# A change to a kernel

A Trainium2 kernel in raw Bass. Each change is traced through the code before it is run; then its result is given, and at the end why.

## The inputs

From the reference program:

~~~python
D_MODEL = 1024
BATCH = 1
SEQ = 1024
DEPTH = 1
D_MIX = D_MODEL
ATTN_HEADS = 8
HEAD_DIM = 64
D_ATTN = ATTN_HEADS * HEAD_DIM
D_CONV = D_MIX - D_ATTN
CONV_GROUPS = 8
CONV_K = 31
DILATED_PATTERNS = ((128, 1), (512, 4), (2048, 16))
BLK = 128
D_FF = 2816
D_IN = 3 * D_ATTN + 2 * D_CONV
EPS = 1e-6
kernel_name = "hybrid_dilated_attn_conformer_conv_macaron"
_drawn_inputs = setup_inputs
def setup_inputs(seed: int = 0) -> dict:
    key = jax.random.key(seed)
    ks = jax.random.split(key, 20)
    L = DEPTH
    def nrm(k, shape, scale):
        return jax.random.normal(k, shape, jnp.float32) * scale
    def gain(k, shape):
        return 1.0 + 0.02 * jax.random.normal(k, shape, jnp.float32)
    return {
        "x": jax.random.normal(ks[0], (BATCH, SEQ, D_MODEL), jnp.float32),
        "ffn1_norm": gain(ks[1], (L, D_MODEL)),
        "ffn1_w_gate": nrm(ks[2], (L, D_MODEL, D_FF), D_MODEL ** -0.5),
        "ffn1_w_up": nrm(ks[3], (L, D_MODEL, D_FF), D_MODEL ** -0.5),
        "ffn1_w_down": nrm(ks[4], (L, D_FF, D_MODEL), D_FF ** -0.5),
        "mix_norm": gain(ks[5], (L, D_MODEL)),
        "w_in": nrm(ks[6], (L, D_MODEL, D_IN), D_MODEL ** -0.5),
        "q_norm": gain(ks[7], (L, HEAD_DIM)),
        "k_norm": gain(ks[8], (L, HEAD_DIM)),
        "conv_w": nrm(ks[9], (L, CONV_K, D_CONV), CONV_K ** -0.5),
        "conv_b": nrm(ks[10], (L, D_CONV), 0.02),
        "conv_ln_g": gain(ks[11], (L, D_CONV)),
        "conv_ln_b": nrm(ks[12], (L, D_CONV), 0.02),
        "w_out": nrm(ks[13], (L, D_MIX, D_MODEL), D_MIX ** -0.5),
        "ffn2_norm": gain(ks[14], (L, D_MODEL)),
        "ffn2_w_gate": nrm(ks[15], (L, D_MODEL, D_FF), D_MODEL ** -0.5),
        "ffn2_w_up": nrm(ks[16], (L, D_MODEL, D_FF), D_MODEL ** -0.5),
        "ffn2_w_down": nrm(ks[17], (L, D_FF, D_MODEL), D_FF ** -0.5),
    }
def setup_inputs(seed=0):
    import zlib
    import numpy as np
    out = dict(_drawn_inputs(seed))
    spreads = {}
    factors = {'ffn1_norm': 6.081,
     'mix_norm': 5.854,
     'q_norm': 8.0,
     'k_norm': 8.0,
     'conv_b': 29.312,
     'conv_ln_g': 47.432,
     'conv_ln_b': 56.912,
     'ffn2_norm': 7.826}
    for name, (base, spread) in spreads.items():
        noise = np.random.default_rng([zlib.crc32(name.encode()), seed]).standard_normal(out[name].shape)
        drawn = base * np.exp(spread * noise) if base else spread * noise
        out[name] = __import__('jax').numpy.asarray(drawn.astype(out[name].dtype))
    for name, factor in factors.items():
        out[name] = (out[name] * factor).astype(out[name].dtype)
    return out
~~~

## The kernel

This version passes the check below. Parts that the changes do not touch are left out, as marked.

~~~python
import concourse.bass as bass
from concourse import mybir
from contextlib import ExitStack
F32 = mybir.dt.float32
F32R = mybir.dt.float32r
ALU = mybir.AluOpType
ACT = mybir.ActivationFunctionType
ds = bass.ds
P = 128
D = 1024
SEQ = 1024
DT = D // P
# ... lines 13 to 16 left out
HEADS, DH = 8, 64
PAIRS = HEADS // 2
TAPS = 31
EPS = 1e-6
NEG = -1e30
SLOTS = 6
UNIT = 1024
U_FFN1 = 0
U_PROJ = U_FFN1 + 6 * CHUNKS
U_V = U_PROJ + 4 * PAIRS
U_WO = U_V + 4
U_FFN2 = U_WO + DT
UNITS = U_FFN2 + 6 * CHUNKS + 4
FILL = {"ffn1": 0, "proj": CHUNKS, "v": CHUNKS + 4, "wo": CHUNKS + 5, "ffn2": CHUNKS + 7}
# ... lines 31 to 36 stand in the diff
C_LG = C_CB + 4
C_LB = C_LG + 4
# ... lines 39 to 45 stand in the diff
        def sb(name, shape, dt):
            return ctx.enter_context(nc.sbuf_tensor(name, shape, dt))
        def sem(name):
            return ctx.enter_context(nc.semaphore(name))
        xh = sb("xh", [P, 8, SEQ], F32R)
        xl = sb("xl", [P, 8, SEQ], F32R)
        h = sb("h", [P, 8, SEQ], F32)
        wraw = sb("wraw", [P, 2, UNIT], F32)
        wh = sb("wh", [P, SLOTS, UNIT], F32R)
        wl = sb("wl", [P, SLOTS, UNIT], F32R)
        ah = sb("ah", [P, 2, SEQ], F32R)
        al = sb("al", [P, 2, SEQ], F32R)
        y = sb("y", [P, 4, SEQ], F32)
# ... lines 59 to 70 stand in the diff
        rowinv = sb("rowinv", [P, 32], F32)
        ps = ctx.enter_context(nc.psum_tensor("ps", [P, 8, 512], F32))
        def flat(buf, first, n):
            return buf[:, first:, :].rearrange("p a n -> p (a n)")[:, 0:n]
        def th(t):
            return slice(t * HALF, (t + 1) * HALF)
        scores = [wraw[:, 0, :], wraw[:, 1, :], flat(tmp, 0, 1024), flat(rt, 0, 1024)]
        table = flat(rt, 2, 1024)
        v_hi = [flat(ah, 0, 2048), flat(al, 0, 2048)]
        v_lo = [flat(wh, 4, 2048), flat(wl, 4, 2048)]
        VEH, VOH, VEL, VOL = (wh[:, k, :] for k in range(4))
        pt_hi = [wl[:, 0, :], wl[:, 2, :]]
        pt_lo = [wl[:, 1, :], wl[:, 3, :]]
        eps_ready = sem("eps_ready")
        x_in = [[sem(f"x_in{t}_{d}") for d in range(4)] for t in range(2)]
        c_in = sem("c_in")
# ... lines 87 to 89 left out
        done = [[sem(f"done{s}_{t}") for t in range(2)] for s in range(4)]
        down_last = sem("down_last")
        gbank = [sem(f"gbank{t}") for t in range(2)]
        ubank = [sem(f"ubank{t}") for t in range(2)]
        a_hi = [sem(f"a_hi{t}") for t in range(2)]
        a_lo = [sem(f"a_lo{t}") for t in range(2)]
        down = sem("down")
# ... lines 97 to 116 stand in the diff
        st_hi = sem("st_hi")
        st_lo = sem("st_lo")
        st_in = [sem(f"st_in{b}") for b in range(2)]
        carried = sem("carried")
        s_rdy = sem("s_rdy")
        x_rdy = sem("x_rdy")
# ... lines 123 to 126 left out
        pth_rdy = sem("pth_rdy")
        ptl_rdy = sem("ptl_rdy")
        pv_rdy = sem("pv_rdy")
        o_rdy = sem("o_rdy")
        mix_hi = sem("mix_hi")
        mix_lo = sem("mix_lo")
        h_back = sem("h_back")
# ... lines 134 to 142 stand in the diff
        def _(sp):
# ... lines 144 to 160 stand in the diff
            def ffn_loads(ph, first):
                f0, f45 = FILL[ph], FILL45[ph]
                with sp.Fori(0, CHUNKS) as i:
                    for s in (4, 5):
                        sp.wait_ge(w_lo[s - 2], i + (f0 + 1))
                        load_unit(i * 6 + (first + s), s % 2)
                    for s in range(4):
                        if s < 2:
                            sp.wait_ge(w_lo[s + 4], i + (f45 + 1))
# ... lines 170 to 172 left out
            def four_loads(ph, steps, first):
                f0 = FILL[ph]
                with sp.Fori(0, steps) as i:
                    for s in range(4):
                        sp.wait_ge(w_lo[(s + 2) % 4], i + (f0 + (1 if s < 2 else 2)))
                        load_unit(i * 4 + (first + 4 + s), s % 2)
            ffn_loads("ffn1", U_FFN1)
            for t in range(2):
# ... lines 181 to 187 stand in the diff
            with sp.Fori(0, 2) as it:
                for b in range(2):
                    sp.wait_ge(st_lo, it * 4 + (2 * b + 2))
                    k0 = 4 * b
                    qh, ql, kh = xl[:, k0, :], xl[:, k0 + 1, :], xl[:, k0 + 2, :]
                    lo, hi = slice(0, DH), slice(DH, P)
                    for dst, src in (
                        (xh[lo, k0, :], qh[lo, :]), (xh[hi, k0, :], ql[lo, :]),
# ... lines 196 to 229 left out
                            pool.tensor_tensor(acc, tmp[:, 0, :], tmp[:, 1, :], ALU.add).then_inc(m["acc"], 1)
                        else:
                            pool.wait_ge(m["acc"], 7 * t + d - 1)
                            pool.tensor_tensor(acc, acc, tmp[:, d % 2, :], ALU.add).then_inc(m["acc"], 1)
# ... lines 234 to 242 left out
        def _(act):
            def norm_squares(ph):
                m = norms[ph]
                for t in range(2):
                    for d in range(DT):
                        if ph == "ffn1":
                            act.wait_ge(x_in[t][d // 2], 16)
                        elif ph == "proj":
# ... lines 251 to 253 left out
                        q = 8 * t + d
                        if q >= 2:
                            act.wait_ge(m["acc"], 7 * t + d - 2 if d > 2 else (7 * t + 1 if d == 2 else 7 * t))
# ... lines 257 to 267 stand in the diff
                f0, f45, b0 = FILL[ph], FILL45[ph], BANKUSE[ph]
                u0 = {"ffn1": U_FFN1, "ffn2": U_FFN2}[ph]
                with act.Fori(0, CHUNKS) as i:
                    for f in range(2):
                        for t in range(2):
                            n = 2 * f + t
                            act.wait_ge(done[2 * f][t], i + (f0 + 1))
                            act.wait_ge(ubank[t], i * 2 + (b0 + f + 1))
# ... lines 276 to 300 left out
            f0, b0 = FILL["proj"], BANKUSE["proj"]
            act.wait_ge(spilled, 32)
            with act.Fori(0, PAIRS) as i:
                for t in range(2):
                    act.wait_ge(done[0][t], i + (f0 + 1))
                    act.wait_ge(ubank[t], i * 2 + (b0 + 1))
                    nc.scalar.activation(tmp[:, t, :], ps[:, 2 * t, :], ACT.Sigmoid).then_inc(gbank[t], 1)
                for s in (0, 1):
                    act.wait_ge(done[s][1], i + (f0 + 1))
                    act.wait_ge(raw_in[s % 2], i * 32 + 16 * ((U_PROJ + 4 + s) // 2 + 1))
                    nc.scalar.activation(wh[:, s, :], wraw[:, s % 2, :], ACT.Copy).then_inc(w_hi[s], 1)
# ... lines 312 to 358 stand in the diff
                    for which, dst in ((0, 0), (1, 2)):
                        src = h[:, ds(it * 4 + (2 * b + which), 1), :].rearrange("p a n -> p (a n)")
                        nc.scalar.activation(xl[:, 4 * b + dst, :], src, ACT.Copy).then_inc(st_hi, 1)
                def probs_hi(n):
                    b, i, e = unit(n)
                    nk = (i + 1) * P
# ... lines 365 to 371 stand in the diff
                    constants_there(act)
# ... lines 373 to 389 stand in the diff
                act.dma_start(wraw[:, s, :], stream[U_WO + s, :, :]).then_inc(raw_in[s], 16)
            def wo_unit(s):
                act.wait_ge(raw_in[s % 2], 16 * ((U_WO + s) // 2 + 1))
                nc.scalar.activation(wh[:, s, :], wraw[:, s % 2, :], ACT.Copy).then_inc(w_hi[s], 1)
            def mix(m):
                act.wait_ge(o_rdy, 32)
                src = h[:, 2 * m, :] if m < 4 else y[:, m - 4, :]
                nc.scalar.activation(xh[:, m, :], src, ACT.Copy).then_inc(mix_hi, 1)
# ... lines 398 to 407 left out
            with act.Fori(0, 2) as i:
                for s in range(4):
                    act.wait_ge(done[s][1], i + (f0 + 1))
                    act.wait_ge(raw_in[s % 2], i * 32 + 16 * ((U_WO + 4 + s) // 2 + 1))
                    nc.scalar.activation(wh[:, s, :], wraw[:, s % 2, :], ACT.Copy).then_inc(w_hi[s], 1)
            norm_squares("ffn2")
            norm_rest("ffn2")
            ffn("ffn2")
        @block.vector
        def _(dve):
            def lo_part(s, value):
                dve.wait_ge(w_hi[s], value)
# ... lines 420 to 434 stand in the diff
            def ffn(ph):
                f0, f45, b0, d0 = FILL[ph], FILL45[ph], BANKUSE[ph], DUSE[ph]
                with dve.Fori(0, CHUNKS) as i:
                    def gated(f, t):
                        dve.wait_ge(gbank[t], i * 2 + (b0 + f + 2))
                        dve.wait_ge(done[2 * f + 1][t], i + (f0 + 1))
                        nc.vector.tensor_tensor(tmp[:, 2 + t, :], tmp[:, t, :], ps[:, 2 * t + 1, :], ALU.mult).then_inc(ubank[t], 1)
# ... lines 442 to 461 left out
                    for q in range(16):
                        add_down(q)
# ... lines 464 to 474 stand in the diff
            ffn("ffn1")
            norm("proj")
            f0, b0 = FILL["proj"], BANKUSE["proj"]
# ... lines 478 to 483 stand in the diff
                    nc.vector.tensor_tensor(glu[:, TAPS - 1 + t * HALF:TAPS - 1 + (t + 1) * HALF], tmp[:, t, :], ps[:, 2 * t + 1, :],
                                            ALU.mult).then_inc(ubank[t], 1)
                lo_part(0, i + (f0 + 2))
                lo_part(1, i + (f0 + 2))
                ytile = y[:, ds(i, 1), :].rearrange("p a n -> p (a n)")
                for k in range(TAPS):
                    if k == 0:
                        dve.wait_ge(ubank[1], i * 2 + (b0 + 2))
# ... lines 492 to 531 stand in the diff
                    for which, hi_at, lo_at in ((0, 0, 1), (1, 2, 3)):
                        dve.wait_ge(st_hi, it * 4 + (2 * b + which + 1))
                        src = h[:, ds(it * 4 + (2 * b + which), 1), :].rearrange("p a n -> p (a n)")
                        nc.vector.tensor_tensor(xl[:, 4 * b + lo_at, :], src, xl[:, 4 * b + hi_at, :].bitcast(F32),
                                                ALU.subtract).then_inc(st_lo, 1)
# ... lines 537 to 546 stand in the diff
                    nk = (i + 1) * P
# ... lines 548 to 570 stand in the diff
                nc.vector.tensor_tensor(xl[:, m, :], src, xh[:, m, :].bitcast(F32), ALU.subtract).then_inc(mix_lo, 1)
            f0 = FILL["wo"]
            for m in range(DT):
# ... lines 574 to 579 left out
            with dve.Fori(0, 2) as i:
                for s in range(4):
                    for t in range(2):
                        dve.wait_ge(done[s][t], i + (f0 + 1))
                        dve.wait_ge(h_back, 16 * DT)
                        tile = h[:, ds(i * 4 + s, 1), th(t)].rearrange("p a n -> p (a n)")
                        nc.vector.tensor_tensor(tile, ps[:, 4 + (2 * s + t) % 4, :], tile, ALU.add).then_inc(wobank, 1)
                    lo_part(s, i + (f0 + 2))
            norm("ffn2")
            ffn("ffn2")
        @block.tensor
        def _(pe):
            def three(out, lhs_hi, lhs_lo, rhs_hi, rhs_lo, start, stop):
# ... lines 593 to 603 stand in the diff
                        pe.wait_ge(ready, d + 1)
                    c = slice(d * P, (d + 1) * P)
                    mm = three(ps[:, bank, :], wh[:, s, c], wl[:, s, c], xh[:, d, th(t)], xl[:, d, th(t)], d == 0, d == DT - 1)
                return mm
            def ffn(ph):
                f0, f45, b0, d0 = FILL[ph], FILL45[ph], BANKUSE[ph], DUSE[ph]
                b_ffn = {"ffn1": 0, "ffn2": 2 * CHUNKS}[ph]
                with pe.Fori(0, CHUNKS) as i:
                    for f in range(2):
                        for t in range(2):
                            ready = norms[ph][f"lo{t}"] if f == 0 else None
# ... lines 615 to 622 left out
                    for q in range(16):
# ... lines 624 to 631 left out
                        for f in range(2):
                            mm = three(ps[:, 4 + q % 4, :], wh[:, 4 + f, c], wl[:, 4 + f, c], ah[:, f, th(t)], al[:, f, th(t)], f == 0, f == 1)
                        mm.then_inc(down_last if q == 15 else down, 1)
            for t in range(2):
                pe.sem_inc(gbank[t], 1)
# ... lines 637 to 643 stand in the diff
            f0, b0 = FILL["proj"], BANKUSE["proj"]
            with pe.Fori(0, PAIRS) as i:
                for part in range(2):
                    for t in range(2):
                        ready = norms["proj"][f"lo{t}"] if part == 0 else None
                        pe.wait_ge(gbank[t], i * 2 + (b0 + part + 1))
                        if t == 0:
                            pe.wait_ge(w_lo[2 * part], i + (f0 + 1))
                        column(2 * t, 2 * part, t, ready).then_inc(done[2 * part][t], 1)
                        pe.wait_ge(ubank[t], i * 2 + (b0 + part + 1))
# ... lines 654 to 711 stand in the diff
                    b, i, e = unit(n)
                    m = n // 2
                    if n % 16 == 0:
                        pe.wait_ge(vs_in, it * 256 + 128 * (b + 1))
                    pe.wait_ge(ptl_rdy, it * NU + (n + 1))
                    if e == 1 and m >= 2:
                        pe.wait_ge(o_rdy, it * 16 + (m - 1))
                    vh, vl = (VOH, VOL) if e else (VEH, VEL)
                    for j in range(i + 1):
                        c = slice(j * P, (j + 1) * P)
                        mm = three(ps[:, 6 + m % 2, 0:P], vh[:, c], vl[:, c], pt_hi[n % 2][:, c], pt_lo[n % 2][:, c],
# ... lines 723 to 735 stand in the diff
                for s in range(4):
                    pe.wait_ge(w_lo[s], i + (f0 + 1))
                    for t in range(2):
                        pe.wait_ge(wobank, i * 8 + (2 * s + t + 1))
                        ready = mix_lo if s == 0 and t == 0 else None
                        column(4 + (2 * s + t) % 4, s, t, ready).then_inc(done[s][t], 1)
            norm_stats("ffn2")
            ffn("ffn2")
def kernel(**inputs):
# ... lines 745 to 761 left out
    units += [np.zeros((P, UNIT), np.float32)] * 4
    def tiles(v):
        return v.reshape(-1, P).T
    smalls = np.concatenate([
        tiles(w["ffn1_norm"][0]), tiles(w["mix_norm"][0]), tiles(w["ffn2_norm"][0]),
        w["conv_w"][0].reshape(TAPS, 4, P).transpose(2, 1, 0).reshape(P, 4 * TAPS),
# ... lines 768 to 774 stand in the diff
    table = np.where(count > 0, -np.log(np.maximum(count, 1)), -NEG).astype(np.float32)
    arrays = {
# ... lines 777 to 785 stand in the diff
    arrays = {f"in_{k}": np.ascontiguousarray(v) for k, v in arrays.items()}
    nc = bacc.Bacc("TRN2", target_bir_lowering=False, num_devices=1)
    args = [nc.dram_tensor(k, a.shape, mybir.dt.from_np(a.dtype), kind="ExternalInput").ap() for k, a in arrays.items()]
    args.append(nc.dram_tensor("outT", (P, DT, SEQ), F32, kind="ExternalOutput").ap())
    build(nc, *args)
    r = run_bass_kernel_spmd(nc, [arrays], core_ids=[0])
    out = r.results[0]["outT"]
    return out.transpose(1, 0, 2).reshape(D, SEQ).T.reshape(1, SEQ, D)
~~~

## The check

Each version is built for the chip and then run in the instruction-level simulator with its race detector on. The run must end, and the outputs must be finite and agree with the reference within bounds. A version can fail by a data race, a semaphore race, a deadlock, NaN or inf, wrong values, a read of memory that it has not written, or a refusal by the build. The simulator fills memory that was never written with NaN and refuses most reads of bytes that still belong to an earlier tile.

## Change 1, to the kernel above

~~~diff
--- before.py
+++ after.py
@@ -31,6 +31,7 @@
 FILL45 = {"ffn1": 0, "ffn2": CHUNKS}
 BANKUSE = {"ffn1": 0, "proj": 2 * CHUNKS, "ffn2": 2 * CHUNKS + 2 * PAIRS}
 DUSE = {"ffn1": 0, "ffn2": 16 * CHUNKS}
+AHEAD = {"ffn1": 4, "proj": 2, "ffn2": 2}
 C_G = {"ffn1": 0, "proj": 8, "ffn2": 16}
 C_CW = 24
 C_CB = C_CW + 4 * TAPS
@@ -39,7 +40,7 @@
 C_QG = C_LB + 4
 C_KG = C_QG + 1
 C_N = C_KG + 1
-def build(nc, xT, stream, smalls, ones_mean, ones_head, ones_conv, ident_in, table_in, outT):
+def build(nc, xT, stream, smalls, cols_in, ident_in, table_in, outT):
     h_spill = nc.dram_tensor("h_spill", (P, DT * SEQ), F32).ap()
     ctx = ExitStack()
     with ctx:
@@ -59,12 +60,11 @@
         glu = sb("glu", [P, TAPS - 1 + SEQ], F32)
         tmp = sb("tmp", [P, 4, HALF], F32)
         rt = sb("rt", [P, 4, HALF], F32)
+        sm = sb("sm", [P, 160], F32)
         consts = sb("consts", [P, C_N], F32)
         eps_col = sb("eps_col", [P, 2], F32)
         negqg = sb("negqg", [P, 1], F32)
-        om = sb("om", [P, P], F32)
-        oh = sb("oh", [P, P], F32)
-        oc = sb("oc", [P, P], F32)
+        cols = sb("cols", [P, 4], F32)
         ident = sb("ident", [P, P], F32)
         negmax = sb("negmax", [P, 32], F32)
         rowsum = sb("rowsum", [P, 32], F32)
@@ -97,20 +97,23 @@
         dbank = sem("dbank")
         norms = {}
         for ph in ("ffn1", "proj", "ffn2"):
-            norms[ph] = {k: sem(f"{ph}_{k}") for k in ("sq", "acc", "stat", "root", "inv", "xn", "hi", "lo0", "lo1")}
+            norms[ph] = {k: sem(f"{ph}_{k}") for k in ("sq", "acc", "stat", "root", "inv", "spread", "scale", "xn", "hi", "lo0", "lo1")}
         spilled = sem("spilled")
         glu_zero = sem("glu_zero")
         tapc = sem("tapc")
         qk_sq = sem("qk_sq")
         qk_stat = sem("qk_stat")
-        qk_rt = sem("qk_rt")
+        qk_rooted = sem("qk_rooted")
         qk_inv = sem("qk_inv")
+        qk_spread = sem("qk_spread")
+        qk_scale = sem("qk_scale")
         qk_n = sem("qk_n")
         qg_neg = sem("qg_neg")
         v_ready = sem("v_ready")
         v_h = sem("v_h")
         v_l = sem("v_l")
-        ln = {k: sem(f"ln_{k}") for k in ("mean", "cent", "sq", "var", "root", "inv", "scaled", "out")}
+        ln = {k: sem(f"ln_{k}") for k in ("mean", "copied", "spread", "m", "cent", "sq", "var", "root", "inv", "vspread",
+                                          "v", "scaled", "out")}
         tab_in = sem("tab_in")
         v_zero = sem("v_zero")
         vs_in = sem("vs_in")
@@ -134,9 +137,10 @@
         wobank = sem("wobank")
         stored = sem("stored")
         def constants_there(eng):
-            eng.wait_ge(c_in, 80)
+            eng.wait_ge(c_in, 48)
         block = ctx.enter_context(nc.Block())
         NU = 32
+        LAG = 3
         def unit(n):
             return n // 16, (n % 16) // 2, 1 - n % 2
         @block.sync
@@ -144,17 +148,15 @@
             def load_unit(n, r):
                 src = stream[ds(n, 1), :, :].rearrange("a p n -> p (a n)")
                 sp.dma_start(wraw[:, r, :], src).then_inc(raw_in[r], 16)
-            sp.dma_start(om[:, :], ones_mean).then_inc(c_in, 16)
+            sp.dma_start(cols[:, :], cols_in).then_inc(c_in, 16)
             sp.dma_start(consts[:, :], smalls).then_inc(c_in, 16)
+            sp.dma_start(ident[:, :], ident_in).then_inc(c_in, 16)
             for t in range(2):
                 for d in range(0, DT, 2):
                     sp.dma_start(h[:, d:d + 2, th(t)], xT[:, d:d + 2, th(t)]).then_inc(x_in[t][d // 2], 16)
                 if t == 0:
                     for s in range(2):
                         load_unit(s, s)
-            sp.dma_start(oh[:, :], ones_head).then_inc(c_in, 16)
-            sp.dma_start(oc[:, :], ones_conv).then_inc(c_in, 16)
-            sp.dma_start(ident[:, :], ident_in).then_inc(c_in, 16)
             for s in range(2, 4):
                 sp.wait_ge(w_lo[s - 2], 1)
                 load_unit(s, s % 2)
@@ -181,7 +183,7 @@
                 sp.wait_ge(dbank, 4 + 16 * (CHUNKS - 1) + 8 * (t + 1))
                 sp.dma_start(h_spill.rearrange("p (d n) -> p d n", d=DT)[:, :, th(t)], h[:, :, th(t)]).then_inc(spilled, 16)
             four_loads("proj", PAIRS, U_PROJ)
-            sp.wait_ge(qk_n, 4 + 4 * PAIRS)
+            sp.wait_ge(ln["v"], 2)
             sp.dma_start(table, table_in).then_inc(tab_in, 16)
             sp.wait_ge(v_l, 8)
             sp.wait_ge(v_zero, 4)
@@ -257,11 +259,20 @@
                         nc.scalar.activation(tmp[:, d % 2, :], h[:, d, th(t)], ACT.Square).then_inc(m["sq"], 1)
             def norm_rest(ph):
                 m = norms[ph]
-                for t in range(2):
+                def spread(t):
+                    act.wait_ge(m["inv"], t + 1)
+                    nc.scalar.activation(rt[:, t, :].rearrange("p (b c) -> p b c", c=P),
+                                         sm[:, 4 * t:4 * t + 4].unsqueeze(2).to_broadcast([P, 4, P]), ACT.Copy).then_inc(m["spread"], 1)
+                def root(t):
                     act.wait_ge(m["stat"], t + 1)
-                    nc.scalar.activation(rt[:, t, :], ps[:, 2 * t, :], ACT.Sqrt, bias=eps_col[:, 0:1]).then_inc(m["root"], 1)
+                    nc.scalar.activation(sm[:, 4 * t:4 * t + 4], ps[:, 2, 4 * t:4 * t + 4], ACT.Sqrt, bias=eps_col[:, 0:1]).then_inc(m["root"], 1)
+                root(0)
+                spread(0)
                 for t in range(2):
                     for d in range(DT):
+                        if t == 0 and d == AHEAD[ph]:
+                            root(1)
+                            spread(1)
                         act.wait_ge(m["xn"], 8 * t + d + 1)
                         nc.scalar.activation(xh[:, d, th(t)], tmp[:, 2 + d % 2, :], ACT.Copy).then_inc(m["hi"], 1)
             def ffn(ph):
@@ -312,47 +323,68 @@
                 for t in range(2):
                     constants_there(act)
                     act.wait_ge(done[2][t], i + (f0 + 1))
-                    act.wait_ge(ubank[t], i * 2 + (b0 + 2))
-                    nc.scalar.activation(h[:, ds(i * 2, 1), th(t)].rearrange("p a n -> p (a n)"), ps[:, 2 * t, :], ACT.Copy).then_inc(qk_sq, 1)
-                    nc.scalar.activation(tmp[:, t, :], ps[:, 2 * t, :], ACT.Square).then_inc(gbank[t], 1)
+                    nc.scalar.activation(h[:, ds(i * 2, 1), th(t)].rearrange("p a n -> p (a n)"), ps[:, 2 * t, :], ACT.Copy).then_inc(gbank[t], 1)
                     constants_there(act)
                     act.wait_ge(done[3][t], i + (f0 + 1))
-                    nc.scalar.activation(h[:, ds(i * 2 + 1, 1), th(t)].rearrange("p a n -> p (a n)"), ps[:, 2 * t + 1, :], ACT.Copy).then_inc(qk_sq, 1)
-                    nc.scalar.activation(tmp[:, 2 + t, :], ps[:, 2 * t + 1, :], ACT.Square).then_inc(ubank[t], 1)
+                    nc.scalar.activation(h[:, ds(i * 2 + 1, 1), th(t)].rearrange("p a n -> p (a n)"), ps[:, 2 * t + 1, :], ACT.Copy).then_inc(ubank[t], 1)
                 for s in (2, 3):
                     act.wait_ge(done[s][1], i + (f0 + 1))
                     act.wait_ge(raw_in[s % 2], i * 32 + 16 * ((U_PROJ + 4 + s) // 2 + 1))
                     nc.scalar.activation(wh[:, s, :], wraw[:, s % 2, :], ACT.Copy).then_inc(w_hi[s], 1)
-                for n in range(4):
-                    act.wait_ge(qk_stat, i * 4 + (n + 1))
-                    act.wait_ge(qk_n, i * 4 + (n + 1))
-                    if n % 2 == 0:
-                        nc.scalar.activation(rt[:, n, :], ps[:, 4 + n, :], ACT.Sqrt, scale=64.0, bias=eps_col[:, 1:2]).then_inc(qk_rt, 1)
-                    else:
-                        nc.scalar.activation(rt[:, n, :], ps[:, 4 + n, :], ACT.Sqrt, bias=eps_col[:, 0:1]).then_inc(qk_rt, 1)
-            for tt in range(8):
+            def v_out(tt):
                 if tt in (3, 7):
                     act.wait_ge(done[3][tt // 4], FILL["v"] + 1)
                 else:
                     act.wait_ge(v_ready, tt + 1 - (tt > 3))
-                nc.scalar.activation(v_hi[tt // 4][:, (tt % 4) * 512:(tt % 4 + 1) * 512], ps[:, 4 + tt % 4, :], ACT.Copy).then_inc(v_h, 1)
-            for t in range(2):
-                for k in range(4):
-                    act.wait_ge(ln["cent"], 4 * t + k + 1)
-                    q = 4 * t + k
-                    if q >= 2:
-                        act.wait_ge(ln["var"], q - 1)
-                    nc.scalar.activation(tmp[:, 2 + k % 2, :], y[:, k, th(t)], ACT.Square).then_inc(ln["sq"], 1)
-            for t in range(2):
-                act.wait_ge(ln["var"], 4 * t + 4)
-                act.wait_ge(ln["cent"], 8)
-                nc.scalar.activation(tmp[:, t, :], ps[:, 2 + t, :], ACT.Sqrt, bias=eps_col[:, 0:1]).then_inc(ln["root"], 1)
-            for t in range(2):
-                for k in range(4):
-                    act.wait_ge(ln["scaled"], 4 * t + k + 1)
-                    nc.scalar.activation(y[:, k, th(t)], y[:, k, th(t)], ACT.Silu, bias=consts[:, C_LB + k:C_LB + k + 1]).then_inc(ln["out"], 1)
-            act.wait_ge(qk_n, 4 + 4 * PAIRS)
-            act.wait_ge(ln["out"], 8)
+                nc.scalar.activation(v_hi[tt // 4][:, (tt % 4) * 512:(tt % 4 + 1) * 512], ps[:, 4 + tt % 2, :], ACT.Copy).then_inc(v_h, 1)
+            def qk_squares(j):
+                for t in range(2):
+                    act.wait_ge(ubank[t], b0 + 2 * PAIRS + 1)
+                if j >= 1:
+                    act.wait_ge(qk_stat, j)
+                for which in range(2):
+                    nc.scalar.activation(flat(tmp, 2 * which, 1024), h[:, 2 * j + which, :], ACT.Square).then_inc(qk_sq, 1)
+            def qk_root(j):
+                act.wait_ge(qk_stat, j + 1)
+                nc.scalar.activation(sm[:, 32 * j:32 * j + 32], ps[:, 6, 32 * j:32 * j + 32], ACT.Sqrt, bias=eps_col[:, 0:1]).then_inc(qk_rooted, 1)
+            def qk_spreads(j):
+                act.wait_ge(qk_inv, j + 1)
+                if j >= 1:
+                    act.wait_ge(qk_scale, j)
+                nc.scalar.activation(flat(rt, 0, 2048).rearrange("p (b c) -> p b c", c=DH),
+                                     sm[:, 32 * j:32 * j + 32].unsqueeze(2).to_broadcast([P, 32, DH]), ACT.Copy).then_inc(qk_spread, 1)
+            def ln_spread(cols_at, ready, out):
+                act.wait_ge(ready, 1)
+                nc.scalar.activation(flat(rt, 0, 1024).rearrange("p (b c) -> p b c", c=P),
+                                     sm[:, cols_at:cols_at + 8].unsqueeze(2).to_broadcast([P, 8, P]), ACT.Copy).then_inc(out, 1)
+            qk_squares(0)
+            v_out(0)
+            v_out(1)
+            v_out(2)
+            for j in range(PAIRS):
+                qk_root(j)
+                qk_spreads(j)
+                v_out(3 + j)
+                if j + 1 < PAIRS:
+                    qk_squares(j + 1)
+            v_out(7)
+            act.wait_ge(ln["mean"], 1)
+            nc.scalar.activation(sm[:, 128:136], ps[:, 6, 128:136], ACT.Copy).then_inc(ln["copied"], 1)
+            ln_spread(128, ln["copied"], ln["spread"])
+            for k in range(4):
+                act.wait_ge(ln["cent"], 8 if k == 3 else k + 5)
+                dst = flat(tmp, 2 * (k % 2), 1024) if k < 2 else flat(rt, 2 * (k % 2), 1024)
+                if k == 2:
+                    act.wait_ge(ln["m"], 2)
+                nc.scalar.activation(dst, y[:, k, :], ACT.Square).then_inc(ln["sq"], 1)
+            act.wait_ge(ln["var"], 1)
+            nc.scalar.activation(sm[:, 136:144], ps[:, 6, 136:144], ACT.Sqrt, bias=eps_col[:, 0:1]).then_inc(ln["root"], 1)
+            ln_spread(136, ln["inv"], ln["vspread"])
+            for k in range(4):
+                act.wait_ge(ln["scaled"], 2 * k + 2)
+                nc.scalar.activation(y[:, k, :], y[:, k, :], ACT.Silu, bias=consts[:, C_LB + k:C_LB + k + 1]).then_inc(ln["out"], 1)
+            act.wait_ge(qk_n, 4 * PAIRS)
+            act.wait_ge(ln["out"], 4)
             act.wait_ge(done[3][1], FILL["v"] + 1)
             with act.Fori(0, 2) as it:
                 for b in range(2):
@@ -365,7 +397,7 @@
                     act.wait_ge(t_rdy, it * NU + (n + 1))
                     if n >= 2:
                         act.wait_ge(pv_rdy, it * NU + n)
-                    nc.scalar.activation(pt_hi[n % 2][:, 0:nk], flat(ps, 4, nk), ACT.Copy).then_inc(pth_rdy, 1)
+                    nc.scalar.activation(pt_hi[n % 2][:, 0:nk], flat(ps, 2 + 2 * (n % 2), nk), ACT.Copy).then_inc(pth_rdy, 1)
                 def head_out(n):
                     b, i, e = unit(n)
                     m = n // 2
@@ -373,17 +405,17 @@
                     act.wait_ge(pv_rdy, it * NU + (n + 2))
                     dst = h[:, ds(it * 4 + 2 * b, 1), i * P:(i + 1) * P].rearrange("p a n -> p (a n)")
                     nc.scalar.activation(dst, ps[:, 6 + m % 2, 0:P], ACT.Copy).then_inc(o_rdy, 1)
-                for n in range(NU + 2):
+                for n in range(NU + LAG + 1):
+                    if LAG <= n < NU + LAG:
+                        probs_hi(n - LAG)
                     if n < NU:
                         b, i, e = unit(n)
                         nk = (i + 1) * P
                         act.wait_ge(x_rdy, it * NU + (n + 1))
                         nc.scalar.activation(scores[n % 4][:, 0:nk], scores[n % 4][:, 0:nk], ACT.Exp, bias=negmax[:, n:n + 1],
                                              scale=-1.0, accum_out=rowsum[:, n:n + 1]).then_inc(p_rdy, 1)
-                    if 1 <= n <= NU:
-                        probs_hi(n - 1)
-                    if n >= 2 and (n - 2) % 2 == 1:
-                        head_out(n - 2)
+                    if n > LAG and (n - LAG - 1) % 2 == 1:
+                        head_out(n - LAG - 1)
             act.wait_ge(ptl_rdy, 2 * NU)
             act.wait_ge(pv_rdy, 2 * NU + 1)
             for s in range(2):
@@ -420,15 +452,19 @@
                 nc.vector.tensor_tensor(wl[:, s, :], wraw[:, s % 2, :], wh[:, s, :].bitcast(F32), ALU.subtract).then_inc(w_lo[s], 1)
             def norm(ph):
                 m = norms[ph]
-                for t in range(2):
+                def inverse(t):
                     dve.wait_ge(m["root"], t + 1)
-                    nc.vector.reciprocal(rt[:, t, :], rt[:, t, :]).then_inc(m["inv"], 1)
+                    nc.vector.reciprocal(sm[:, 4 * t:4 * t + 4], sm[:, 4 * t:4 * t + 4]).then_inc(m["inv"], 1)
+                inverse(0)
+                for t in range(2):
                     for d in range(DT):
                         q = 8 * t + d
-                        dve.wait_ge(m["inv"], t + 1)
+                        if q == AHEAD[ph]:
+                            inverse(1)
+                        dve.wait_ge(m["scale"], t + 1)
                         g = C_G[ph] + d
                         nc.vector.scalar_tensor_tensor(out=tmp[:, 2 + d % 2, :], in0=h[:, d, th(t)], scalar=consts[:, g:g + 1],
-                                                       in1=rt[:, t, :], op0=ALU.mult, op1=ALU.mult).then_inc(m["xn"], 1)
+                                                       in1=ps[:, 3 + 4 * t, :], op0=ALU.mult, op1=ALU.mult).then_inc(m["xn"], 1)
                         dve.wait_ge(m["hi"], q + 1)
                         nc.vector.tensor_tensor(xl[:, d, th(t)], tmp[:, 2 + d % 2, :], xh[:, d, th(t)].bitcast(F32),
                                                 ALU.subtract).then_inc(m[f"lo{t}"], 1)
@@ -464,11 +500,11 @@
                         if q == 3:
                             lo_part(2, i + (f0 + 2))
                             lo_part(3, i + (f0 + 2))
+            dve.sem_inc(tapc, 1)
             nc.vector.memset(eps_col[:, 0:1], EPS).then_inc(eps_ready, 1)
             nc.vector.memset(eps_col[:, 1:2], 64 * EPS).then_inc(eps_ready, 1)
-            dve.sem_inc(qk_n, 4)
-            dve.wait_ge(c_in, 80)
-            nc.vector.tensor_scalar(negqg[:, :], consts[:, C_QG:C_QG + 1], -1.0, None, ALU.mult).then_inc(qg_neg, 1)
+            dve.wait_ge(c_in, 48)
+            nc.vector.tensor_scalar(negqg[:, :], consts[:, C_QG:C_QG + 1], -0.125, None, ALU.mult).then_inc(qg_neg, 1)
             for s in range(4):
                 lo_part(s, 1)
             norm("ffn1")
@@ -478,6 +514,7 @@
             dve.wait_ge(qg_neg, 1)
             dve.wait_ge(glu_zero, 1)
             with dve.Fori(0, PAIRS) as i:
+                dve.wait_ge(tapc, i * TAPS + 1)
                 for t in range(2):
                     dve.wait_ge(gbank[t], i * 2 + (b0 + 2))
                     dve.wait_ge(done[1][t], i + (f0 + 1))
@@ -492,40 +529,47 @@
                         nc.vector.tensor_scalar(ytile, glu[:, 0:SEQ], consts[:, ds(i * TAPS + C_CW, 1)], consts[:, ds(i + C_CB, 1)],
                                                 ALU.mult, ALU.add).then_inc(tapc, 1)
                     else:
-                        dve.wait_ge(tapc, i * TAPS + k)
+                        dve.wait_ge(tapc, i * TAPS + (k + 1))
                         nc.vector.scalar_tensor_tensor(out=ytile, in0=glu[:, k:k + SEQ], scalar=consts[:, ds(i * TAPS + (C_CW + k), 1)],
                                                        in1=ytile, op0=ALU.mult, op1=ALU.add).then_inc(tapc, 1)
                     if k == 18:
                         lo_part(2, i + (f0 + 2))
                         lo_part(3, i + (f0 + 2))
-                for n in range(4):
-                    t, which = n // 2, n % 2
-                    dve.wait_ge(qk_rt, i * 4 + (n + 1))
-                    nc.vector.reciprocal(rt[:, n, :], rt[:, n, :]).then_inc(qk_inv, 1)
-                for n in range(4):
-                    t, which = n // 2, n % 2
-                    dve.wait_ge(qk_inv, i * 4 + (n + 1))
-                    tile = h[:, ds(i * 2 + which, 1), th(t)].rearrange("p a n -> p (a n)")
-                    gain = consts[:, C_KG:C_KG + 1] if which else negqg[:, 0:1]
-                    nc.vector.scalar_tensor_tensor(out=tile, in0=tile, scalar=gain, in1=rt[:, n, :], op0=ALU.mult,
-                                                   op1=ALU.mult).then_inc(qk_n, 1)
-            for tt in range(8):
+            def v_out(tt):
                 dve.wait_ge(v_h, tt + 1)
                 c = slice((tt % 4) * 512, (tt % 4 + 1) * 512)
-                nc.vector.tensor_tensor(v_lo[tt // 4][:, c], ps[:, 4 + tt % 4, :], v_hi[tt // 4][:, c].bitcast(F32),
+                nc.vector.tensor_tensor(v_lo[tt // 4][:, c], ps[:, 4 + tt % 2, :], v_hi[tt // 4][:, c].bitcast(F32),
                                         ALU.subtract).then_inc(v_l, 1)
-            for t in range(2):
-                dve.wait_ge(ln["mean"], t + 1)
-                for k in range(4):
+            def qk_inverse(j):
+                dve.wait_ge(qk_rooted, j + 1)
+                nc.vector.reciprocal(sm[:, 32 * j:32 * j + 32], sm[:, 32 * j:32 * j + 32]).then_inc(qk_inv, 1)
+            def qk_scaled(j):
+                dve.wait_ge(qk_scale, j + 1)
+                for n in range(4):
+                    tile = h[:, 2 * j + n // 2, th(n % 2)]
+                    gain = consts[:, C_KG:C_KG + 1] if n >= 2 else negqg[:, 0:1]
+                    nc.vector.scalar_tensor_tensor(out=tile, in0=tile, scalar=gain, in1=ps[:, n, :], op0=ALU.mult,
+                                                   op1=ALU.mult).then_inc(qk_n, 1)
+            v_out(0)
+            v_out(1)
+            v_out(2)
+            for j in range(PAIRS):
+                qk_inverse(j)
+                v_out(3 + j)
+                qk_scaled(j)
+            v_out(7)
+            dve.wait_ge(ln["m"], 2)
+            for k in range(4):
+                for t in range(2):
                     nc.vector.tensor_tensor(y[:, k, th(t)], y[:, k, th(t)], ps[:, t, :], ALU.subtract).then_inc(ln["cent"], 1)
-            for t in range(2):
-                dve.wait_ge(ln["root"], t + 1)
-                nc.vector.reciprocal(tmp[:, t, :], tmp[:, t, :]).then_inc(ln["inv"], 1)
-                dve.wait_ge(ln["inv"], t + 1)
-                dve.wait_ge(ln["sq"], 8)
-                for k in range(4):
+            dve.wait_ge(ln["root"], 1)
+            nc.vector.reciprocal(sm[:, 136:144], sm[:, 136:144]).then_inc(ln["inv"], 1)
+            dve.wait_ge(ln["v"], 2)
+            dve.wait_ge(ln["sq"], 4)
+            for k in range(4):
+                for t in range(2):
                     nc.vector.scalar_tensor_tensor(out=y[:, k, th(t)], in0=y[:, k, th(t)], scalar=consts[:, C_LG + k:C_LG + k + 1],
-                                                   in1=tmp[:, t, :], op0=ALU.mult, op1=ALU.mult).then_inc(ln["scaled"], 1)
+                                                   in1=ps[:, 2 + t, :], op0=ALU.mult, op1=ALU.mult).then_inc(ln["scaled"], 1)
             dve.wait_ge(tab_in, 16)
             with dve.Fori(0, 2) as it:
                 for b in range(2):
@@ -537,10 +581,10 @@
                 def masked(n):
                     b, i, e = unit(n)
                     nk = (i + 1) * P
-                    if n < 3:
+                    if n < 2:
                         dve.wait_ge(s_rdy, it * NU + (n + 1))
                         nc.vector.memset(rowinv[:, n:n + 1], 0.0).then_inc(carried, 1)
-                    nc.vector.tensor_tensor_reduce(scores[n % 4][:, 0:nk], flat(ps, 2 * (n % 2), nk), table[:, SEQ - nk:SEQ], 1.0, 3e38,
+                    nc.vector.tensor_tensor_reduce(scores[n % 4][:, 0:nk], flat(ps, 0, nk), table[:, SEQ - nk:SEQ], 1.0, 3e38,
                                                    ALU.add, ALU.min, negmax[:, n:n + 1]).then_inc(x_rdy, 1)
                 def normalised(n):
                     b, i, e = unit(n)
@@ -548,23 +592,23 @@
                     dve.wait_ge(p_rdy, it * NU + (n + 1))
                     nc.vector.reciprocal(rowinv[:, n:n + 1], rowsum[:, n:n + 1]).then_inc(inv_rdy, 1)
                     dve.wait_ge(inv_rdy, it * NU + (n + 1))
+                    if n + 2 < NU:
+                        dve.wait_ge(s_rdy, it * NU + (n + 3))
                     nc.vector.tensor_scalar(scores[n % 4][:, 0:nk], scores[n % 4][:, 0:nk], rowinv[:, n:n + 1], None,
                                             ALU.mult).then_inc(pn_rdy, 1)
                 def probs_lo(n):
                     b, i, e = unit(n)
                     nk = (i + 1) * P
                     dve.wait_ge(pth_rdy, it * NU + (n + 1))
-                    if n + 3 < NU:
-                        dve.wait_ge(s_rdy, it * NU + (n + 4))
-                    nc.vector.tensor_tensor(pt_lo[n % 2][:, 0:nk], flat(ps, 4, nk), pt_hi[n % 2][:, 0:nk].bitcast(F32),
+                    nc.vector.tensor_tensor(pt_lo[n % 2][:, 0:nk], flat(ps, 2 + 2 * (n % 2), nk), pt_hi[n % 2][:, 0:nk].bitcast(F32),
                                             ALU.subtract).then_inc(ptl_rdy, 1)
-                for n in range(NU + 2):
+                for n in range(NU + LAG):
                     if n < NU:
                         masked(n)
+                    if n >= LAG:
+                        probs_lo(n - LAG)
                     if 1 <= n <= NU:
                         normalised(n - 1)
-                    if n >= 2:
-                        probs_lo(n - 2)
             def mix(m):
                 dve.wait_ge(mix_hi, m + 1)
                 src = h[:, 2 * m, :] if m < 4 else y[:, m - 4, :]
@@ -593,11 +637,20 @@
                 nc.tensor.matmul(out, lhs_hi, rhs_hi, start=start, stop=False)
                 nc.tensor.matmul(out, lhs_hi, rhs_lo, start=False, stop=False)
                 return nc.tensor.matmul(out, lhs_lo, rhs_hi, start=False, stop=stop)
+            def turn_scales(bank, spread, blocks):
+                for b in range(blocks):
+                    mm = nc.tensor.transpose(ps[:, bank + b // 4, (b % 4) * P:(b % 4 + 1) * P], spread[:, b * P:(b + 1) * P], ident[:, :])
+                return mm
             def norm_stats(ph):
                 m = norms[ph]
                 for t in range(2):
                     pe.wait_ge(m["acc"], 7 * (t + 1))
-                    nc.tensor.matmul(ps[:, 2 * t, :], om[:, :], rt[:, 2 + t, :], start=True, stop=True).then_inc(m["stat"], 1)
+                    for b in range(4):
+                        mm = nc.tensor.matmul(ps[:, 2, 4 * t + b:4 * t + b + 1], rt[:, 2 + t, b * P:(b + 1) * P], cols[:, 0:1],
+                                              start=True, stop=True)
+                    mm.then_inc(m["stat"], 1)
+                    pe.wait_ge(m["spread"], t + 1)
+                    turn_scales(3 + 4 * t, rt[:, t, :], 4).then_inc(m["scale"], 1)
             def column(bank, s, t, ready=None):
                 for d in range(DT):
                     if ready is not None:
@@ -637,7 +690,7 @@
             pe.sem_inc(dbank, 4)
             pe.sem_inc(wobank, 4)
             pe.sem_inc(pv_rdy, 1)
-            pe.wait_ge(c_in, 80)
+            pe.wait_ge(c_in, 48)
             norm_stats("ffn1")
             ffn("ffn1")
             norm_stats("proj")
@@ -654,58 +707,87 @@
                         if t == 0:
                             pe.wait_ge(w_lo[2 * part + 1], i + (f0 + 1))
                         column(2 * t + 1, 2 * part + 1, t).then_inc(done[2 * part + 1][t], 1)
-                for n in range(4):
-                    t, which = n // 2, n % 2
-                    pe.wait_ge((ubank if which else gbank)[t], i * 2 + (b0 + 3))
-                    nc.tensor.matmul(ps[:, 4 + n, :], oh[:, :], tmp[:, 2 * which + t, :], start=True, stop=True).then_inc(qk_stat, 1)
-            pe.wait_ge(qk_rt, 4 * PAIRS)
-            for tt in range(8):
-                if tt >= 4:
-                    pe.wait_ge(v_l, tt - 3)
+            def v_rows(tt):
+                if tt >= 2:
+                    pe.wait_ge(v_l, tt - 1)
                 for d in range(DT):
                     s, r = d // 2, d % 2
                     if tt == 0 and r == 0:
                         pe.wait_ge(w_lo[s], FILL["v"] + 1)
                     c = slice(tt * P, (tt + 1) * P)
                     w = slice(r * 512, (r + 1) * 512)
-                    mm = three(ps[:, 4 + tt % 4, :], xh[:, d, c], xl[:, d, c], wh[:, s, w], wl[:, s, w], d == 0, d == DT - 1)
+                    mm = three(ps[:, 4 + tt % 2, :], xh[:, d, c], xl[:, d, c], wh[:, s, w], wl[:, s, w], d == 0, d == DT - 1)
                     if tt in (3, 7) and r == 1:
                         mm.then_inc(done[s][tt // 4], 1)
                 if tt not in (3, 7):
                     mm.then_inc(v_ready, 1)
-            pe.wait_ge(tapc, PAIRS * TAPS)
+            def qk_stats(j):
+                pe.wait_ge(qk_sq, 2 * j + 2)
+                for n in range(16):
+                    mm = nc.tensor.matmul(ps[:, 6, 32 * j + 2 * n:32 * j + 2 * n + 2], flat(tmp, 0, 2048)[:, n * P:(n + 1) * P],
+                                          cols[:, 1:3], start=True, stop=True)
+                mm.then_inc(qk_stat, 1)
+            def qk_turn(j):
+                pe.wait_ge(qk_spread, j + 1)
+                if j == 0:
+                    for t in range(2):
+                        pe.wait_ge(gbank[t], b0 + 2 * PAIRS + 1)
+                        pe.wait_ge(ubank[t], b0 + 2 * PAIRS + 1)
+                else:
+                    pe.wait_ge(qk_n, 4 * j)
+                turn_scales(0, flat(rt, 0, 2048), 16).then_inc(qk_scale, 1)
+            def ln_means(col, src, done_sem):
+                for b in range(8):
+                    for k in range(4):
+                        mm = nc.tensor.matmul(ps[:, 6, col + b:col + b + 1], src(k)[:, b * P:(b + 1) * P], cols[:, 3:4],
+                                              start=(k == 0), stop=(k == 3))
+                mm.then_inc(done_sem, 1)
+            v_rows(0)
+            v_rows(1)
+            v_rows(2)
+            qk_stats(0)
+            for j in range(PAIRS):
+                v_rows(3 + j)
+                qk_turn(j)
+                if j + 1 < PAIRS:
+                    qk_stats(j + 1)
+            pe.wait_ge(tapc, PAIRS * TAPS + 1)
+            ln_means(128, lambda k: y[:, k, :], ln["mean"])
+            v_rows(7)
+            pe.wait_ge(ln["spread"], 1)
+            pe.wait_ge(qk_n, 4 * PAIRS)
             for t in range(2):
-                for k in range(4):
-                    mm = nc.tensor.matmul(ps[:, t, :], oc[:, :], y[:, k, th(t)], start=(k == 0), stop=(k == 3))
-                mm.then_inc(ln["mean"], 1)
+                turn_scales(t, rt[:, t, :], 4).then_inc(ln["m"], 1)
+            pe.wait_ge(ln["sq"], 4)
+            ln_means(136, lambda k: flat(tmp if k < 2 else rt, 2 * (k % 2), 1024), ln["var"])
+            pe.wait_ge(ln["vspread"], 1)
             for t in range(2):
-                for k in range(4):
-                    pe.wait_ge(ln["sq"], 4 * t + k + 1)
-                    nc.tensor.matmul(ps[:, 2 + t, :], oc[:, :], tmp[:, 2 + k % 2, :], start=(k == 0), stop=(k == 3)).then_inc(ln["var"], 1)
-            pe.wait_ge(ln["root"], 2)
+                turn_scales(2 + t, rt[:, t, :], 4).then_inc(ln["v"], 1)
             with pe.Fori(0, 2) as it:
                 def score(n):
                     b, i, e = unit(n)
                     if n % 16 == 0:
                         pe.wait_ge(st_in[b], it * 128 + 128)
-                    if n >= 2:
-                        pe.wait_ge(x_rdy, it * NU + (n - 1))
+                    if n >= 1:
+                        pe.wait_ge(x_rdy, it * NU + n)
                     nk = (i + 1) * P
                     rows = slice(DH * e, DH * e + DH)
                     q = slice(i * P, (i + 1) * P)
                     for c in range(0, nk, 512):
                         w = min(512, nk - c)
-                        out = ps[:, 2 * (n % 2) + c // 512, 0:w]
+                        out = ps[:, c // 512, 0:w]
                         nc.tensor.matmul(out, xh[:, 4 * b + e, q], xh[:, 4 * b + 2 + e, c:c + w], start=True, stop=False)
                         mm = nc.tensor.matmul(out, xl[rows, 4 * b, q], xl[rows, 4 * b + 3, c:c + w], start=False, stop=True)
                     mm.then_inc(s_rdy, 1)
                 def turn(n):
                     b, i, e = unit(n)
                     pe.wait_ge(pn_rdy, it * NU + (n + 1))
-                    if n >= 1:
-                        pe.wait_ge(ptl_rdy, it * NU + n)
+                    if n == 0:
+                        pe.wait_ge(ln["scaled"], 8)
+                    if n >= 2:
+                        pe.wait_ge(ptl_rdy, it * NU + (n - 1))
                     for j in range(i + 1):
-                        mm = nc.tensor.transpose(ps[:, 4 + j // 4, (j % 4) * P:(j % 4 + 1) * P], scores[n % 4][:, j * P:(j + 1) * P],
+                        mm = nc.tensor.transpose(ps[:, 2 + 2 * (n % 2) + j // 4, (j % 4) * P:(j % 4 + 1) * P], scores[n % 4][:, j * P:(j + 1) * P],
                                                  ident[:, :])
                     mm.then_inc(t_rdy, 1)
                 def weighted(n):
@@ -723,13 +805,13 @@
                                    e == 1 and j == 0, e == 0 and j == i)
                     mm.then_inc(pv_rdy, 1)
                 score(0)
-                for n in range(NU + 2):
+                for n in range(NU + LAG + 1):
+                    if n > LAG:
+                        weighted(n - LAG - 1)
                     if n + 1 < NU:
                         score(n + 1)
                     if 1 <= n <= NU:
                         turn(n - 1)
-                    if n >= 2:
-                        weighted(n - 2)
             f0 = FILL["wo"]
             pe.wait_ge(o_rdy, 32)
             with pe.Fori(0, 2) as i:
@@ -768,7 +850,7 @@
         tiles(w["conv_b"][0]), tiles(w["conv_ln_g"][0]), tiles(w["conv_ln_b"][0]),
         np.tile(w["q_norm"][0], 2)[:, None], np.tile(w["k_norm"][0], 2)[:, None]], axis=1)
     head = np.arange(P) // DH
-    same_head = np.where(head[:, None] == head[None, :], 1.0 / DH, 0.0).astype(np.float32)
+    cols = np.stack([np.full(P, 1.0 / D), (head == 0) / DH, (head == 1) / DH, np.full(P, 1.0 / 512)], 1).astype(np.float32)
     dist = np.arange(P)[:, None] + (SEQ - P) - np.arange(SEQ)[None, :]
     count = sum(((dist >= 0) & (dist <= window) & (dist % step == 0)).astype(int)
                 for window, step in ((128, 1), (512, 4), (2048, 16)))
@@ -777,9 +859,7 @@
         "xT": w["x"][0].T.reshape(DT, P, SEQ).transpose(1, 0, 2),
         "stream": np.stack(units),
         "smalls": smalls,
-        "ones_mean": np.full((P, P), 1.0 / D, np.float32),
-        "ones_head": same_head,
-        "ones_conv": np.full((P, P), 1.0 / 512, np.float32),
+        "cols": cols,
         "ident": np.eye(P, dtype=np.float32),
         "table": table,
     }
~~~

### Trace

1. The hunks, in order.
- `AHEAD` gives the norm split points 4, 2, 2. `build` takes one `cols_in`; `om`, `oh`, `oc` go, and `sm` [P,160] and `cols` [P,4] arrive.
- Semaphores: norms gain `spread` and `scale`; qk gains `qk_rooted`, `qk_spread`, `qk_scale`; `ln` gets a new set. `c_in` target is 48; `LAG = 3`.
- SP: three constant loads, and the table load waits on `ln["v"]`.
- ACT norm: root in `sm`, broadcast into `rt`. Projection: copies only. Then q/k and V are interleaved, and layer norm follows. Attention moves to lag 3.
- DVE: `tapc` offset 1, gain -0.125, PSUM scales, new attention order.
- PE: column statistics in banks 2 and 6, `turn_scales` into banks 3, 7 and 0–3; scores use banks 0,1, and turns use 2,3 or 4,5.
- Host: `cols` array.

2. Constants. Are all three loads covered? `cols`, `consts` and `ident` each add 16, so 48 is exact and is the full count. PE waits 48 before its first use of `cols` and `ident`. SBUF loses 1536 bytes and gains 656, so space shrinks.

3. Norm arithmetic. `rt[:, 2 + t, b*P:...]` is the stationary operand [128 features, 128 positions], and `cols[:, 0:1]` holds 1/D. The result is [128 positions, 1] in bank 2, column 4t+b. The spread repeats it 128 times; the transpose gives out[c, p] = scale(p) in bank 3+4t. This is the tile DVE reads as `in1`, its only PSUM input. Layout agrees.

4. Norm order, `AHEAD` 4. Can ACT and DVE block each other? DVE finishes q=3 after `hi` 4, then `inverse(1)` waits `root` 2. ACT finishes d=3 and issues `root(1)`, which waits `stat` 2. PE gives that after `scale` 1 and `acc` 14; all ACT squares were issued before `norm_rest`. No cycle. With 2 the trip is the same.
Bank 2: PE's t=1 statistics follow `spread` 1, hence `root(0)` has finished reading. Bank 3 is overwritten by a t=1 column, which needs `lo1`. Bank 7 is read for t=1 while PE may run t=0 columns in banks 0 and 1. Down writes reach bank 7 only after the t=1 columns, which need `lo1`. For `proj` and `ffn2`, bank 7's last adds precede the t=1 squares that feed `acc` 14.

5. Projection. The removed `act.wait_ge(ubank[t], ...)` guarded `tmp`. Can ACT overwrite `tmp[:, t]` while DVE reads it? The next Sigmoid waits `ubank` b0+2(i+1)+1 = b0+2i+3. That comes from the k copy, which needed `done[3]`, which needed PE's wait for `ubank` b0+2i+2, DVE's product. Closed. `gbank` goes b0+2i+1, +2 (Sigmoid), +3 (q copy), both on ACT in FIFO order, so no wait is met by the wrong one. Finals are b0+9 on both, equal to `b0 + 2 * PAIRS + 1`.

6. `tapc`. It starts at 1; tap k waits 31i+k+1, which is exactly k taps of this trip. i=3, k=30 waits 124; final 125 = `PAIRS * TAPS + 1`.

7. V rows. Banks alternate 4,5; tt waits `v_l` tt-1, so V tile tt-2 has been read. `v_ready` increments at tt 0,1,2,4,5,6; tt=4 waits 4, tt=6 waits 6. tt 3 and 7 use `done[3]`. These match.

8. q/k statistics. `qk_squares(j)` writes all of `tmp` after `qk_stat` j. n=0..15 fills columns 32j+2n and +1 of bank 6 with heads 0 and 1. The spread has 32 blocks of 64, so transposed block n carries head 0 on partitions 0–63 and head 1 on 64–127. Banks 0,1 are q and 2,3 are k, agreeing with DVE's `n // 2`, `n % 2`. Old q scale was 1/sqrt(64(ms+eps)), which equals 0.125/sqrt(ms+eps). Values agree.
Bank 6 collision between `qk_stats(j+1)` and `qk_root(j)`? PE waits for squares j+1, which ACT issues after root j. Banks 0–3 are reused after `qk_n` 4j. `rt` is rewritten after `qk_scale` j.

9. Deadlock in this interleave. j=0: PE does rows 3 (needs `v_l` 2) then the turn (needs spread 1). ACT does root 0, spread 0, V 3, squares 1; DVE does inverse 0, V 3, scaled 0. j=3: PE rows 6 need `v_l` 5; DVE did V 5 in trip 2. Rows 7 need `v_l` 6, done in trip 3 after V 6. No cycle.

10. Layer norm. `ln_spread(128, ...)` waits only `copied`; may PE still read `rt` for `qk_turn(3)`? `copied` follows `mean`, whose matmuls follow that turn on PE, and the Trainium skill's TensorE page states that matmuls complete in program order. Closed.
Squares k wait `cent` 5, 6, 7, 8 against needs of 2, 4, 6, 8. Squares 2 and 3 land in `rt`; `ln["m"]` 2 releases `rt` 0,1. `ln_means(136)` reads exactly those four buffers. Each start/stop group in bank 6 finishes before the next starts, so the PSUM page's clearing of written-bits across a bank harms nothing. `ln["vspread"]` rewrites `rt` 0,1 after `var`. The table load into `rt` 2,3 waits `ln["v"]` 2, past the last read. `sm` columns end at 144 of 160. `ln["out"]` has four increments and ACT waits 4; `qk_n` final is 16.

11. Attention scores. Score n writes banks 0,1 after `x_rdy` n, i.e. masked n-1. Does masked n≥2 have its score? DVE trip n-1 runs `normalised(n-2)`, waiting `s_rdy` n+1. n=2: wait 3. n=31: wait 32. Masked 0 and 1 wait themselves. Score n+1 needs masked n, which precedes `normalised(n-1)` on DVE; no cycle.
Entry into banks 0,1 from the layer norm: `sq` 4 implies `cent` 8. Banks 2,3: turn 0 waits `ln["scaled"]` 8.

12. Turns and buffers. Turn n waits `ptl_rdy` n-1, so both readers of turn n-2 are done. Scores slot n%4: masked n needs turn n-4 finished; `probs_lo(n-4)` ran in DVE trip n-1 behind `pth_rdy`, behind `t_rdy`. `pt_hi`: unit n waits `pv_rdy` n; initial 1 plus n-1 weighted units, so unit n-2 is finished.
Middle trip 10: ACT `probs_hi(7)` needs turn 7 (PE trip 8) and weighted 5 (PE trip 9), which needs `probs_lo(5)` (DVE trip 8). `head_out(5)` was at ACT trip 9, after PE trip 9's weighted 5. Acyclic.
Last: weighted 31 at PE trip 35, `probs_lo(31)` at DVE 34, `probs_hi(31)` at ACT 34, `head_out(31)` at ACT 35. Loop bounds 36, 35, 36 agree.

13. Second `it`. Weighted 0 writes bank 6 with no `o_rdy` wait. It needs `ptl_rdy` 33, hence `probs_hi(0)` of the new trip, issued by ACT after `head_out(31)`; ACT is strict FIFO. Score 0 follows weighted 31, which waited `ptl_rdy` 32, so masked 31 is past. WO columns reuse banks 4–7 after `o_rdy` 32. These close.

14. Pool's waits before `v_zero` and ACT's wait on `eps_ready` are in left-out, unaltered lines; nothing printed conflicts. The riskiest new access is the single score bank pair read by masked n, closed by `dve.wait_ge(s_rdy, it * NU + (n + 3))` in the earlier `normalised`. No fault was found in counts, banks or layout, so the forecast is a pass.

Verdict before the run: it passes the check (chance of passing: 82 in 100).

### Result

The version passed the check.

## Why change 1 passed

A near version failed with a data race:

~~~text
RaceCondition: Single-core race (core 0)
WRITE(glu) without proper synchronization with prior op READ(glu) which is DVE instruction #442, but this WRITE is only synchronized with DVE instructions through #441.
[cut]
~~~

From that version to this one:

~~~diff
--- before.py
+++ after.py
@@ -104,5 +104,4 @@
         qk_sq = sem("qk_sq")
         qk_stat = sem("qk_stat")
-        qk_nat = sem("qk_nat")
         qk_rooted = sem("qk_rooted")
         qk_inv = sem("qk_inv")
@@ -502,4 +501,5 @@
                             lo_part(2, i + (f0 + 2))
                             lo_part(3, i + (f0 + 2))
+            dve.sem_inc(tapc, 1)
             nc.vector.memset(eps_col[:, 0:1], EPS).then_inc(eps_ready, 1)
             nc.vector.memset(eps_col[:, 1:2], 64 * EPS).then_inc(eps_ready, 1)
@@ -515,4 +515,5 @@
             dve.wait_ge(glu_zero, 1)
             with dve.Fori(0, PAIRS) as i:
+                dve.wait_ge(tapc, i * TAPS + 1)
                 for t in range(2):
                     dve.wait_ge(gbank[t], i * 2 + (b0 + 2))
@@ -529,5 +530,5 @@
                                                 ALU.mult, ALU.add).then_inc(tapc, 1)
                     else:
-                        dve.wait_ge(tapc, i * TAPS + k)
+                        dve.wait_ge(tapc, i * TAPS + (k + 1))
                         nc.vector.scalar_tensor_tensor(out=ytile, in0=glu[:, k:k + SEQ], scalar=consts[:, ds(i * TAPS + (C_CW + k), 1)],
                                                        in1=ytile, op0=ALU.mult, op1=ALU.add).then_inc(tapc, 1)
@@ -751,5 +752,5 @@
                 if j + 1 < PAIRS:
                     qk_stats(j + 1)
-            pe.wait_ge(tapc, PAIRS * TAPS)
+            pe.wait_ge(tapc, PAIRS * TAPS + 1)
             ln_means(128, lambda k: y[:, k, :], ln["mean"])
             v_rows(7)
~~~

The easiest place to break is `glu` between projection trips. Trip i+1 writes `glu[:, TAPS - 1 + t * HALF:...]` on DVE, while tap k = 30 of trip i still has to read `glu[:, k:k + SEQ]`.

In the passing kernel before the change, DVE ended each trip with four reciprocals and `dve.wait_ge(qk_inv, i * 4 + (n + 1))`. Reaching those counts meant DVE instructions queued after tap 30 had completed, so tap 30 had too. The change moves that block out of the loop and its waits go with it. What remains is tap 30's own `tapc` wait, which covers only tap 29.

The near version had exactly this gap. Its message says the `glu` write is ordered through DVE #441 but not with the read #442; likely #441 is tap 29 and #442 is tap 30.

The passing version adds `dve.wait_ge(tapc, i * TAPS + 1)` before the writes. With `dve.sem_inc(tapc, 1)` at the start, trip 1 waits 32 = 1 + 31, which is every tap of trip 0. Tap waits become `i * TAPS + (k + 1)` and PE waits 125 = 1 + 4·31.

The deciding rule, from the message, is that queue order on DVE does not order a write after an earlier read; a completion wait or an explicit drain must.

On a chip. No chip run of this version is shown, and a pass in the simulator leaves that open.

The trace in hindsight. The counts in step 6 (124, 125) are right, but that step checked only tap-to-tap waits and the total. No step tested the next trip's `glu` write against tap 30 or mentioned the new wait at the top of the loop. Step 14 named the score banks as riskiest instead.

Step 9 is false at "Rows 7 need `v_l` 6, done in trip 3 after V 6": the sixth increment is V 5, in trip 2. Likewise the `v_l` 5 that rows 6 need comes from V 4, in trip 1. The no-cycle finding stands.

Step 4's claims on bank 7 and step 14's on Pool and `eps_ready` rested on left-out lines; the run reported no fault there.

To carry over. When a block is moved out of a loop, list the completion waits it held and check that the next trip's first write to each reused buffer still waits for the last read of the trip before, even on the same engine.
